# A change to a kernel

A Trainium2 kernel in raw Bass. Each change is traced through the code before it is run; then its result is given, and at the end why.

## The inputs

From the reference program:

~~~python
D_MODEL = 1024
BATCH = 1
SEQ = 512
DEPTH = 1
D_MIX = D_MODEL
N_MIXERS = 4
GROUP_W = D_MIX // N_MIXERS
HEAD_DIM = 64
N_HEADS_G = GROUP_W // HEAD_DIM
SSD_STATE = 128
SSD_CONV = 4
SSD_CHUNK = 128
RWKV_DECAY_LORA = 32
RWKV_A_LORA = 32
RWKV_GATE_LORA = 64
RWKV_GN_EPS = 64e-5
GLA_DK = GROUP_W // 2
GLA_HEAD_K = GLA_DK // N_HEADS_G
GLA_GATE_LORA = 16
GLA_GATE_TAU = 16.0
GLA_CHUNK = 64
MLSTM_CONV = 4
MLSTM_CHUNK = 64
N_EXPERTS = 32
TOP_K = 4
D_EXPERT = D_MODEL
SWIGLU_LIMIT = 7.0
SWIGLU_ALPHA = 1.702
EXPERT_BLOCK = 128
PLE_DIM = 256
DEEPNORM_ALPHA = (2 * DEPTH) ** 0.25
DEEPNORM_BETA = (8 * DEPTH) ** -0.25
LN_EPS = 1e-5
NORM_EPS = 1e-5
SSD_SPLITS = (GROUP_W, GROUP_W, SSD_STATE, SSD_STATE, N_HEADS_G)
RWKV_SPLITS = (GROUP_W, GROUP_W, GROUP_W, RWKV_DECAY_LORA, RWKV_A_LORA, RWKV_GATE_LORA)
GLA_SPLITS = (GLA_DK, GLA_DK, GROUP_W, GLA_GATE_LORA, GROUP_W)
MLSTM_SPLITS = (GROUP_W, GROUP_W, GROUP_W, N_HEADS_G, N_HEADS_G, GROUP_W)
DEPTH_2 = 2
def setup_inputs(seed=0):
    out = dict(first_inputs(seed))
    for name, value in second_inputs(seed + 1).items():
        if name != "x":
            out[name + "_2"] = value
    return out
def setup_inputs(seed=0):
    import zlib
    import numpy as np
    out = dict(_drawn_inputs(seed))
    spreads = {}
    factors = {'mlstm_i_b': 8.0,
     'ln_emb_g_2': 5.235,
     'ln_emb_b_2': 4.945,
     'ret_gn_g_2': 8.0,
     'ln1_g_2': 3.838,
     'ln1_b_2': 3.746,
     'ln2_g_2': 4.088,
     'ln2_b_2': 3.875}
    for name, (base, spread) in spreads.items():
        noise = np.random.default_rng([zlib.crc32(name.encode()), seed]).standard_normal(out[name].shape)
        drawn = base * np.exp(spread * noise) if base else spread * noise
        out[name] = __import__('jax').numpy.asarray(drawn.astype(out[name].dtype))
    for name, factor in factors.items():
        out[name] = (out[name] * factor).astype(out[name].dtype)
    return out
~~~

## The kernel

This version passes the check below. Parts that the changes do not touch are left out, as marked.

~~~python
from contextlib import ExitStack
import concourse.bass as bass
import numpy as np
from concourse import mybir
F32 = mybir.dt.float32
ALU = mybir.AluOpType
ACT = mybir.ActivationFunctionType
AX = mybir.AxisListType
P = 128
D = 1024
KT = D // P
SEQ = 512
TT = SEQ // P
# ... lines 14 to 16 left out
CH = 64
E = 32
TOP = 4
SWIGLU_ALPHA, SWIGLU_LIMIT = 1.702, 7.0
ROWS_B = 96
GROUPS = 3
GROUP = 32
SPLITS = -(-SEQ // ROWS_B)
# ... lines 25 to 32 left out
SLOTS = 6
PIECE = KT * 512
PAD = 3
F_SSD, F_MQK, F_GLA, F_RWKV, F_ROWS = 0, 4, 8, 10, 17
NF = 18
T_Z, T_MV, T_MOG, T_GV, T_GOG = 0, 256, 512, 768, 1024
NT = 1280
META = 16
# ... lines 41 to 54 left out
LAYER_SIGNALS = dict(
    early_slots_free=1, forget_asked=1, forget_given=1, fox_max=30, fox_out=30, fox_out_drained=30, fox_scores=30,
    fox_scores_drained=30, fox_turned=36, fox_turned_drained=36, fox_weights_ready=30, layer_scalar_drained=90,
    layer_scalar_filled=90, layer_scalar_step=29, layer_start=5, layer_vector_drained=135, layer_vector_filled=135,
# ... lines 59 to 73 left out
CONST3 = Layout(before=P, iota=P, split=SPLITS)
# ... lines 75 to 78 left out
ROWS = Layout(ssd_d=H, ssd_g=W, rwkv_g=W, rwkv_b=W, gla_g=W, m_g=W)
# ... lines 80 to 115 left out
    def pool(w, s, t, first=False):
# ... lines 117 to 136 left out
        self.engine, self.own, self.count, self.last = engine, own, {}, None
    def did(self, instruction, sem=None):
        sem = self.own if sem is None else sem
        instruction.then_inc(sem, 1)
        self.count[sem.name] = self.count.get(sem.name, 0) + 1
        self.last = (sem, self.count[sem.name])
        return self.count[sem.name]
    def settle(self):
        self.engine.wait_ge(*self.last)
# ... lines 146 to 150 left out
    def __init__(self, engine, i, own, per, credit, passed=None):
        self.engine, self.i, self.own, self.per, self.credit, self.passed = engine, i, own, per, credit, passed
# ... lines 153 to 157 left out
    def did(self, instruction, sem=None):
        sem = self.own if sem is None else sem
        instruction.then_inc(sem, 1)
        self.count[sem.name] = self.count.get(sem.name, 0) + 1
        assert self.count[sem.name] <= self.per[sem.name]
        self.last = (sem, self.count[sem.name])
    def settle(self):
        self.wait(*self.last)
# ... lines 166 to 170 left out
class TurnRing:
    def __init__(self, psum, first, filled, drained, banks=3):
        self.psum, self.first, self.filled, self.drained, self.banks = psum, first, filled, drained, banks
        self.sent = self.taken = 0
    def bank(self, turn):
        turn.wait(self.drained, self.sent + 1 - self.banks)
        return self.psum[:, self.first + self.sent % self.banks, :]
    def ship(self, turn, matmul):
        turn.did(matmul, self.filled)
        self.sent += 1
        return self.sent
    def take(self, turn):
        self.taken += 1
        turn.wait(self.filled, self.taken)
        return self.psum[:, self.first + (self.taken - 1) % self.banks, :]
class BankRing:
    def __init__(self, psum, first, filled, drained, banks=3):
        self.psum, self.first, self.filled, self.drained, self.banks = psum, first, filled, drained, banks
        self.sent = self.taken = 0
    def bank(self, pe):
        if self.sent >= self.banks:
            pe.wait_ge(self.drained, self.sent - self.banks + 1)
        return self.psum[:, self.first + self.sent % self.banks, :]
    def ship(self, matmul):
        matmul.then_inc(self.filled, 1)
        self.sent += 1
        return self.sent
    def take(self, engine):
        self.taken += 1
        engine.wait_ge(self.filled, self.taken)
        return self.psum[:, self.first + (self.taken - 1) % self.banks, :]
def build(nc, io):
    with ExitStack() as ctx:
        sems = {}
        def sem(name):
            if name not in sems:
                sems[name] = ctx.enter_context(nc.semaphore(name))
            return sems[name]
        def sb(name, words):
            return ctx.enter_context(nc.sbuf_tensor(name, [P, words], F32))
# ... lines 211 to 214 left out
        arena = sb("arena", arena_words)
        psum = ctx.enter_context(nc.psum_tensor("psum", [P, 8, 512], F32))
        used = [0]
        def take(words):
            at = used[0]
            used[0] += words
            assert used[0] <= arena_words, (used[0], arena_words)
            return arena[:, at:at + words]
# ... lines 223 to 225 left out
        rows = take(ROWS.width)
# ... lines 227 to 234 left out
        ones = CONST1(c1, "ones")
# ... lines 236 to 282 left out
        at_mix = at_feat + NF * (PAD + SEQ)
        ffn = y
        x1 = arena[:, at_tok:at_tok + TT * D].rearrange("p (t d) -> p t d", t=TT)
        y_t = arena[:, at_feat:at_feat + KT * SEQ].rearrange("p (k s) -> p k s", k=KT)
        x1_t = arena[:, at_mix:at_mix + KT * SEQ].rearrange("p (k s) -> p k s", k=KT)
        ln_emb = ring[:, (3 + 2) % SLOTS * PIECE + 2 * D:(3 + 2) % SLOTS * PIECE + 4 * D].rearrange("p (k d) -> p k d", k=2)
        ln_par = arena[:, at_mix + KT * SEQ:at_mix + KT * SEQ + 2 * D].rearrange("p (k d) -> p k d", k=2)
        used[0] = at_mix + KT * SEQ + 2 * D
        router_w = take(KT * E).rearrange("p (k e) -> p k e", k=KT)
        router_b = take(E)
        block_expert = take(NB).bitcast(mybir.dt.int32)
        block_count = take(1).bitcast(mybir.dt.int32)
        ln_stats = take(5 * 12).rearrange("p (t s) -> p t s", t=5)
        ln_mean = take(5 * 2).rearrange("p (t s) -> p t s", t=5)
        used[0] = at_feat + KT * SEQ
# ... lines 298 to 312 stand in the diff
        rows_in = take(D)
        xg = take(KT * ROWS_B).rearrange("p (k r) -> p k r", k=KT)
        hid = take(GROUPS * 256).rearrange("p (g n) -> p g n", g=GROUPS)
        hid_t = take(KT * ROWS_B).rearrange("p (k r) -> p k r", k=KT)
        y_out = take(GROUPS * 256).rearrange("p (g n) -> p g n", g=GROUPS)
        assert used[0] <= at_feat + KT * SEQ
        swi = arena[:, at_mix:at_mix + GROUPS * 512].rearrange("p (g n) -> p g n", g=GROUPS)
        sig = arena[:, at_mix + GROUPS * 512:at_mix + GROUPS * 768].rearrange("p (g n) -> p g n", g=GROUPS)
        b_gu = arena[:, at_mix + GROUPS * 768:at_mix + GROUPS * 768 + 512]
        given_rows = ring[:, 0:3 * PIECE].rearrange("p (b n d) -> p b n d", b=3, n=TOP)
        h_t = y_t
        p_t = arena[:, at_mix + 3 * D:at_mix + 3 * D + 2 * SEQ].rearrange("p (k s) -> p k s", k=2)
        ple_gate = arena[:, at_mix:at_mix + TT * 512].rearrange("p (b s) -> p b s", b=TT)
# ... lines 326 to 349 left out
        h2 = arena[:, at_y - D:at_y + TT * D].rearrange("p (t d) -> p t d", t=NT2)
# ... lines 351 to 374 left out
        lv_ring = TurnRing(psum, 0, sem("layer_vector_filled"), sem("layer_vector_drained"))
        la_ring = TurnRing(psum, 3, sem("layer_scalar_filled"), sem("layer_scalar_drained"))
# ... lines 377 to 392 left out
        v_ring = BankRing(psum, 0, sem("vector_bank_filled"), sem("vector_bank_drained"))
        a_ring = BankRing(psum, 3, sem("scalar_bank_filled"), sem("scalar_bank_drained"))
        x_landed, setup_landed = sem("x_landed"), sem("setup_landed")
        landed = [sem(f"weights_landed_{s}") for s in range(SLOTS)]
        dve_step, act_step = sem("vector_step"), sem("scalar_step")
# ... lines 398 to 411 left out
        def _(pe):
# ... lines 413 to 452 left out
            def decayed_attention():
# ... lines 454 to 472 left out
                for g in range(2 * H):
# ... lines 474 to 477 left out
                    for i in range(TT):
# ... lines 479 to 487 left out
                        waiting.append((g * TT + i, v_ring.ship(mm)))
# ... lines 489 to 561 left out
            def rwkv_tile(t):
# ... lines 563 to 614 left out
                for h in range(H):
                    mm = pe.matmul(bank[half[h], h // 2 * P:(h // 2 + 1) * P], r_xau[:, h, 0:HD], r_mt[:, h // 2, 0, h % 2, 1, :], start=True, stop=True,
                                   skip_group_check=True)
# ... lines 618 to 633 left out
                for c in range(2):
# ... lines 635 to 639 left out
                    for f in range(2):
                        pe.matmul(bank[:, f * P:(f + 1) * P], r_gt[:, c, f, :], state[:, f, :], start=(f == 0), stop=False,
                                  skip_group_check=True)
                    for h in range(H):
                        at = h * HD
                        cols_of = slice(h % 2 * HD, (h % 2 + 1) * HD)
                        pe.matmul(bank[half[h], at:at + HD], r_dtok[chunk, h // 2, cols_of], r_xau[chunk, h, HD:P],
                                  start=False, stop=False, skip_group_check=True)
                        mm = pe.matmul(bank[half[h], at:at + HD], r_dtok[chunk, 2 + h // 2, cols_of], v_tok[chunk, t, h * HD:(h + 1) * HD],
                                       start=False, stop=True, skip_group_check=True)
                    v_ring.ship(mm)
                    for f in range(2):
                        mm = pe.matmul(out[chunk, f * P:(f + 1) * P], r_rot[:, f, chunk], state[:, f, :],
                                       start=False, stop=True, skip_group_check=True)
# ... lines 654 to 658 left out
            def transposed_tile(source, t, ready=None):
                if ready is not None:
                    pe.wait_ge(ready, t + 1)
                for half in range(2):
                    bank = a_ring.bank(pe)
                    for k in range(4):
# ... lines 665 to 681 stand in the diff
                        bank = v_ring.bank(pe)
# ... lines 683 to 707 stand in the diff
                for t in range(TT):
                    mm = transpose(bank[0:E, t * P:(t + 1) * P], gates[:, t, :])
                job = v_ring.ship(mm)
# ... lines 711 to 716 left out
            def experts():
                def turn_rows(half):
                    bank = psum[:, TURN_BANK[half], :]
                    for k in range(4):
                        at = (4 * half + k) * P
                        mm = transpose(bank[:, k * ROWS_B:(k + 1) * ROWS_B], rows_in[0:ROWS_B, at:at + P], ROWS_B)
                    return mm
                def gate_up(p, done):
                    w = slot[(3 + p) % SLOTS].rearrange("p k n -> p (k n)").rearrange("p (k n) -> p k n", k=2)
                    for g in range(GROUPS):
                        if p == 0:
                            done(g, None)
                        for kk in range(2):
                            k = 2 * p + kk
                            for j in range(4):
                                mm = pe.matmul(psum[j * GROUP:(j + 1) * GROUP, g, :], xg[:, k, g * GROUP:(g + 1) * GROUP],
                                               w[:, kk, j * 512:(j + 1) * 512], start=(k == 0), stop=(k == KT - 1),
                                               skip_group_check=True)
                        done(g, mm)
                def pick_rows(half):
                    for k in range(4):
                        at = (4 * half + k) * P
                        for t in range(TT):
                            mm = pe.matmul(psum[:, TURN_BANK[half], k * ROWS_B:(k + 1) * ROWS_B], x1[:, t, at:at + P],
                                           first_rows[:, t, :], start=(t == 0), stop=(t == TT - 1), skip_group_check=True)
                    return mm
                pe.wait_ge(a_ring.drained, a_ring.sent)
                pe.wait_ge(sem("first_rows_ready"), 1)
# ... lines 745 to 749 left out
                pe.wait_ge(first_turned, 1)
                def first_used(g, mm):
                    if mm is not None and g == GROUPS - 1:
                        mm.then_inc(piece_used, 1)
                gate_up(0, first_used)
                pe.wait_ge(turn_drained, 1)
                pe.wait_ge(sem("routed"), 2)
                blocks = block_number(pe)
                with pe.Fori(0, blocks) as i:
                    T = Turn(pe, i, None, PER, CREDIT)
                    def used(g, mm):
                        if g == GROUPS - 1:
                            T.did(mm, piece_used)
# ... lines 763 to 791 left out
                    for half in range(2):
                        T.wait(expert_landed[4 + half], 16)
                        w = slot[(7 + half) % SLOTS].rearrange("p k n -> p (k n)").rearrange("p (k n) -> p k n", k=4)
                        for g in range(GROUPS):
                            if half == 0:
                                T.wait(turn_drained, 2 + g)
                            for kk in range(4):
                                k = 4 * half + kk
                                for j in range(4):
                                    mm = pe.matmul(psum[j * GROUP:(j + 1) * GROUP, 3 + g, 0:256], hid_t[:, k, g * GROUP:(g + 1) * GROUP],
                                                   w[:, kk, j * 256:(j + 1) * 256], start=(k == 0), stop=(k == KT - 1),
                                                   skip_group_check=True)
# ... lines 804 to 811 left out
            def gated_embedding():
# ... lines 813 to 815 left out
                turned_job = transposed_tile(ffn, 0, sem("ffn_ready"))
                for t in range(TT):
                    pe.wait_ge(a_ring.drained, turned_job)
                    for half in range(2):
# ... lines 820 to 825 left out
                            mm = pe.matmul(bank, p_t[:, k, t * P:(t + 1) * P], w_proj[:, k * D + half * 512:k * D + (half + 1) * 512],
                                           start=(k == 0), stop=(k == 1))
                        v_ring.ship(mm)
# ... lines 829 to 835 stand in the diff
            def layer(T):
                lv_ring.sent = la_ring.sent = 0
                def weights(n):
# ... lines 839 to 855 left out
                def project():
                    turned(h2, range(0, D, P), sem("layer_start"), 1)
# ... lines 858 to 901 left out
                def retention():
# ... lines 903 to 919 left out
                    for h in range(RH):
                        half = slice(h % 2 * HD, h % 2 * HD + HD)
                        for seg, (i, a, b) in enumerate(SEGMENTS):
# ... lines 923 to 927 left out
                            waiting.append((h, i, a, b, seg, lv_ring.ship(T, mm)))
# ... lines 929 to 931 left out
                def pool():
                    for t in reversed(range(NT2)):
                        n = SIZE[t]
                        bank = lv_ring.bank(T)
                        for g in range(4):
# ... lines 937 to 940 left out
                            if t:
                                m = SIZE[t - 1]
                                before = CONST4(c4, "pool_before" if t > 1 else "pool_meta", g * P, (g + 1) * P)
# ... lines 944 to 1016 left out
                def rows_product(bank, t, tiles, lhs, rhs):
                    for k in range(tiles):
                        if t:
                            mm = pe.matmul(bank[0:SIZE[t], :], lhs(k), rhs(k), start=(k == 0), stop=(k == tiles - 1))
                        else:
                            at = k % 4 * 32
                            mm = pe.matmul(bank[at:at + META, :], lhs(k), rhs(k), start=(k < 4), stop=(k >= tiles - 4),
                                           skip_group_check=True)
# ... lines 1025 to 1034 left out
                def feed_forward():
                    turned(h2, range(0, D, P), sem("mid_ready"))
# ... lines 1037 to 1071 left out
        def _(sp):
# ... lines 1073 to 1079 left out
            for dst, name in SETUP:
                src = io[name]
                part = src.shape[0]
                if name == "rows":
                    sp.dma_start(dst, src.broadcast_to([P, ROWS.width])).then_inc(setup_landed, 16)
# ... lines 1085 to 1112 left out
            sp.dma_start(x1, io["x"]).then_inc(sem("x_rows_landed"), 16)
            sp.dma_start(ln_par, io["ln1"].broadcast_to([P, 2 * D])).then_inc(sem("ln_landed"), 16)
            sp.dma_start(router_w, io["router_w"]).then_inc(sem("router_landed"), 16)
            sp.dma_start(router_b, io["router_b"].broadcast_to([P, E])).then_inc(sem("router_landed"), 16)
            sp.dma_start(c3, io["const3"]).then_inc(sem("router_landed"), 16)
            sp.dma_start(b_down[0:E, :], io["b_down"]).then_inc(sem("router_landed"), 16)
            for k in (4, 5):
                sp.wait_ge(*slot_free[3 + k])
                sp.dma_start(expert_slot(k), expert_source(0, k)).then_inc(expert_landed[k], 16)
            def load_bias(e):
                sp.dma_start(b_gu, io["b_gu"][bass.ds(e, 1), :, :].rearrange("o p n -> (o p) n")).then_inc(bias_landed, 16)
            sp.wait_ge(sem("routed"), 2)
            sp.dma_start(p_t, io["p_t"]).then_inc(sem("p_landed"), 16)
            load_bias(0)
            blocks = block_number(sp)
            def expert_of(n):
                return sp.value_load(block_expert[0:1, n], min_val=0, max_val=E - 1)
            def load_expert(e, k):
# ... lines 1131 to 1134 left out
            with sp.Fori(1, blocks) as i:
# ... lines 1136 to 1142 left out
                after = expert_of(bass.ds(i + 1, 1))
                sp.wait_ge(piece_used, i * USED + 3)
                load_expert(after, 0)
# ... lines 1146 to 1160 left out
            sp.dma_start(ln_par, io["ln2"].broadcast_to([P, 2 * D])).then_inc(sem("ln_landed"), 16)
            sp.dma_start(ln_emb, io["ln_emb"].broadcast_to([P, 2 * D])).then_inc(sem("ln_landed"), 16)
            sp.dma_start(h2[0:META, 0, :], io["meta"]).then_inc(sem("meta_landed"), 16)
            with sp.Fori(0, LAYERS) as i:
# ... lines 1165 to 1176 left out
                T.wait(sem("layer_start"), NT2)
# ... lines 1178 to 1181 left out
                sp.dma_start(rows2, io["rows2"][bass.ds(i, 1), :].broadcast_to([P, ROWS2.width])).then_inc(params, 16)
# ... lines 1183 to 1191 left out
                sp.dma_start(ln_par2, io["ln_mid"][bass.ds(i, 1), :].broadcast_to([P, 2 * D])).then_inc(sem("layer_ln_landed"), 16)
# ... lines 1193 to 1195 left out
                sp.dma_start(ln_par2, io["ln_end"][bass.ds(i, 1), :].broadcast_to([P, 2 * D])).then_inc(sem("layer_ln_landed"), 16)
                for n in range(W_DOWN, LAYER_PIECES):
                    load_piece3(n)
            sp.wait_ge(sem("layer_start"), NT2 * (1 + LAYERS))
            sp.dma_start(io["out"].rearrange("(t p) d -> p t d", p=P), h2[:, 1:, :]).then_inc(out_landed, 16)
            sp.wait_ge(out_landed, 16)
        @block.gpsimd
        def _(pool):
            pool.memset(y[:, TT - 1, :], 0.0).then_inc(sem("zeros_ready"), 1)
            pool.wait_ge(sem("zeros_landed"), 16)
            pool.wait_ge(sem("x1_ready"), TT)
            pool.wait_ge(sem("dest_ready"), 1)
            for t in range(TT):
                for n in range(TOP):
                    at = TOP * t + n
                    pool.indirect_dma_start(x_sorted, bass.IndirectOffsetOnAxis(ap=dest[:, at:at + 1], axis=0),
                                            x1[:, t, :], None).then_inc(sem("scattered"), 16)
# ... lines 1213 to 1222 left out
        def _(act):
# ... lines 1224 to 1245 left out
            def gates():
# ... lines 1247 to 1265 left out
            def rows_root(S, t, parts=P):
                root(S, ln_mean[0:parts, t, 1:2])
# ... lines 1268 to 1321 left out
            def transposed_tile(out, t):
                for half in range(2):
                    bank = a_ring.take(act)
                    A.did(act.copy(out[:, 4 * half:4 * half + 4, t * P:(t + 1) * P], bank.rearrange("p (k s) -> p k s", k=4)),
                          a_ring.drained)
            def route():
                act.wait_ge(sem("gate_asked"), 1)
                A.did(act.activation(gate4[:, :, 0:TOP], gate4[:, :, 0:TOP], ACT.Exp), sem("gate_given"))
            def experts():
                def rows_out(half, turn_done):
                    turn_done(act.copy(xg[:, 4 * half:4 * half + 4, :],
                                       psum[:, TURN_BANK[half], 0:4 * ROWS_B].rearrange("p (k r) -> p k r", k=4)))
                for half in range(2):
                    act.wait_ge(turn_filled, half + 1)
                    rows_out(half, lambda ins: A.did(ins, turn_drained if half else first_turned))
                act.wait_ge(sem("scattered"), 16 * TT * TOP)
                act.dma_start(rows_in[0:ROWS_B, :], x_sorted[ROWS_B:2 * ROWS_B, :]).then_inc(rows_landed, 16)
                act.wait_ge(sem("routed"), 2)
                blocks = block_number(act)
                act.sem_inc(y_drained, GROUPS)
                with act.Fori(0, blocks) as i:
                    T = Turn(act, i, None, PER, CREDIT)
                    for g in range(GROUPS):
                        T.wait(swish_asked, g + 1)
# ... lines 1346 to 1348 left out
                    act.dma_start(rows_in[0:ROWS_B, :], x_sorted[bass.ds((i + 2) * ROWS_B, ROWS_B), :]).then_inc(rows_landed, 16)
                    for g in range(GROUPS):
                        T.wait(turn_filled, 3 + g)
                        bank = psum[:, TURN_BANK[2 + g], 0:256].rearrange("p (c j r) -> p c j r", c=2, j=4)
# ... lines 1353 to 1355 left out
                    for g in range(GROUPS):
                        T.wait(y_filled, g + 1)
                        T.did(act.copy(y_out[:, g, :], psum[:, 3 + g, 0:256]), y_drained)
                    T.wait(y_drained, GROUPS)
                    for j in range(4):
                        dst = y_sorted[bass.ds(i * ROWS_B, ROWS_B), j * 256:(j + 1) * 256].rearrange("(g r) n -> r g n", g=GROUPS)
# ... lines 1362 to 1369 stand in the diff
                    for half in range(2):
                        n = 2 * t + half
                        bank = a_ring.take(act)
# ... lines 1373 to 1375 left out
                        mark["ple_gates"].append(a_ring.taken)
                        if half == 0 and t + 1 < TT:
                            transposed_tile(h_t, t + 1)
                    rows_root(A, t)
                    rows_root(A, t)
            for t in range(TT):
                transposed_tile(y_t, t)
            rows_root(A, 0)
            for t in range(1, TT):
                rows_root(A, t)
                transposed_tile(x1_t, t - 1)
            transposed_tile(x1_t, TT - 1)
            route()
            experts()
            gated_embedding()
            def layer(T):
# ... lines 1392 to 1415 left out
                def forget_gate():
# ... lines 1417 to 1421 left out
                    T.did(act.activation(f_row[0:FH, 1, :], f_row[0:FH, 1, :], ACT.Ln, bias=ones[0:FH, 0:1]), sem("forget_given"))
                def forget():
# ... lines 1424 to 1443 left out
                    for h in range(FH):
                        for i in range(NT2):
# ... lines 1446 to 1449 left out
                            waiting.append((i, n))
# ... lines 1451 to 1479 left out
        def _(dve):
            V = Steps(dve, dve_step)
            V.roots = 0
            def then(ins, s=None):
                V.did(ins, s)
                V.settle()
# ... lines 1486 to 1532 left out
            def decayed_attention():
# ... lines 1534 to 1552 left out
                def collect(g):
# ... lines 1554 to 1557 left out
                    if m == 0:
                        V.did(dve.scalar_tensor_tensor(y[:, :, h * HD:(h + 1) * HD], xs_tok[:, :, h * HD:(h + 1) * HD],
                                                       ROWS(rows, "ssd_d", h, h + 1), acc, ALU.mult, ALU.add), sums_drained)
                    else:
# ... lines 1562 to 1567 left out
                        V.did(dve.tensor_tensor(y[:, :, 3 * W + h * HD:3 * W + (h + 1) * HD], acc,
                                                den.rearrange("p (t o) -> p t o", o=1).broadcast_to([P, TT, HD]), ALU.mult), sums_drained)
# ... lines 1570 to 1617 left out
            def gla():
# ... lines 1619 to 1632 left out
                c3 = gla_cum.rearrange("p (c s) -> p c s", s=CH)
# ... lines 1634 to 1743 left out
            def rwkv_tile(t):
# ... lines 1745 to 1810 left out
                V.did(dve.tensor_copy(y[:, t, W:2 * W], psum[:, 6 + t % 2, 0:W]), sem("rwkv_out_drained"))
# ... lines 1812 to 1821 left out
            then(dve.tensor_tensor(heads_of(norm_tmp.rearrange("p (t w) -> p t w", t=TT), H), heads_of(v_tok, H),
                                   r_bonus.rearrange("p t (h o) -> p t h o", o=1).broadcast_to([P, TT, H, HD]), ALU.mult))
            then(dve.tensor_tensor(yr, yr, norm_tmp.rearrange("p (t w) -> p t w", t=TT), ALU.add))
            then(dve.tensor_tensor(yr, yr, g_tok, ALU.mult), sem("mixed"))
            def norm_rows(S, row, t, par, ready=None, parts=P):
                stats, mean, deviation = ln_stats[0:parts, t, :], ln_mean[0:parts, t, 0:1], ln_mean[0:parts, t, 1:2]
                S.settle()
                for half in range(2):
                    S.did(dve.bn_stats(stats[:, half * 6:half * 6 + 6], row[:, half * 512:(half + 1) * 512]))
                S.settle()
                S.hold()
                S.did(dve.bn_aggr(ln_mean[0:parts, t, :], stats), variance_ready)
                S.settle()
                S.roots += 1
                S.did(dve.scalar_tensor_tensor(row, row, mean, par[0:parts, 0, :], ALU.subtract, ALU.mult))
                S.wait(root_ready, S.roots)
                S.did(dve.reciprocal(deviation, deviation))
                S.settle()
                S.did(dve.scalar_tensor_tensor(row, row, deviation, par[0:parts, 1, :], ALU.mult, ALU.add), ready)
            def mix_out():
                dve.wait_ge(sem("x_rows_landed"), 16)
                dve.wait_ge(sem("ln_landed"), 16)
                for half in range(2):
                    part = slice(half * 512, (half + 1) * 512)
                    for t in range(TT):
                        bank = v_ring.take(dve)
# ... lines 1848 to 1861 stand in the diff
                then(dve.tensor_reduce(blocks_of.rearrange("p (e o) -> p e o", o=1), passed, AX.X, ALU.add))
                then(dve.tensor_scalar(blocks_of[:, 0:1], blocks_of[:, 0:1], 1.0, None, ALU.max))
                then(dve.tensor_tensor_scan(blocks_end, ones[:, 0:E], blocks_of, 0.0, ALU.mult, ALU.add))
                then(dve.tensor_tensor(base_of, blocks_end, blocks_of, ALU.subtract))
                then(dve.scalar_tensor_tensor(pos, base_of.rearrange("p (o e) -> p o e", o=1).broadcast_to([P, TT, E]), float(ROWS_B), pos,
                                              ALU.mult, ALU.add))
# ... lines 1868 to 1877 stand in the diff
                                       iota[:, 0:NB].rearrange("p (n o) -> p n o", o=1).broadcast_to([P, NB, E]), ALU.is_le))
# ... lines 1879 to 1914 stand in the diff
                for t in range(TT):
                    for half in range(2):
                        part = slice(half * 512, (half + 1) * 512)
                        bank = v_ring.take(dve)
                        V.did(dve.scalar_tensor_tensor(ffn[:, t, part], x1[:, t, part], ALPHA1, bank, ALU.mult, ALU.add), v_ring.drained)
                V.settle()
            def experts():
# ... lines 1922 to 1924 left out
                with dve.Fori(0, blocks) as i:
                    T = Turn(dve, i, own, per, CREDIT)
                    def bias_and_clip(g):
                        gate, up = swi[:, g, 0:256], swi[:, g, 256:512]
                        T.wait(gu_filled, g + 1)
                        T.did(dve.tensor_tensor(swi[:, g, :], psum[:, g, :], b_gu, ALU.add), gu_drained)
# ... lines 1931 to 1940 left out
                    T.did(dve.tensor_copy(xg[:, 0:4, :], psum[:, TURN_BANK[0], 0:4 * ROWS_B].rearrange("p (k r) -> p k r", k=4)),
# ... lines 1942 to 1947 left out
                    weigh_up(1)
                    weigh_up(2)
# ... lines 1950 to 1955 stand in the diff
                    for n in range(TOP):
                        then(dve.scalar_tensor_tensor(ffn[:, t, :], given_rows[:, t % 3, n, :], gate_of[t][n], ffn[:, t, :],
# ... lines 1958 to 1966 stand in the diff
                        bank = v_ring.take(dve)
                        dve.wait_ge(a_ring.drained, mark["ple_gates"][n])
# ... lines 1969 to 1971 left out
                    norm_rows(V, ffn[:, t, :], t, ln_par)
                    norm_rows(V, ffn[:, t, :], t, ln_emb, sem("layer_start"))
            mix_out()
            route()
# ... lines 1976 to 1978 left out
            def layer(T):
                lv_ring.taken = 0
                def then(ins, s=None):
                    T.did(ins, s)
                    T.settle()
# ... lines 1984 to 2088 left out
                def forget():
# ... lines 2090 to 2103 left out
                    for h in range(FH):
# ... lines 2105 to 2110 left out
                        for i in range(NT2):
# ... lines 2112 to 2123 left out
                            then(dve.tensor_reduce(row_max[0:m, n % 4:n % 4 + 1], p, AX.X, ALU.max, negate=True), sem("fox_max"))
                            waiting.append((h, i, n))
# ... lines 2126 to 2129 left out
                def add_rows(nth, normed, half_done=None):
                    for half in range(2):
                        for t in range(NT2):
                            m, part = SIZE[t], slice(half * 512, (half + 1) * 512)
                            bank = lv_ring.take(T)
                            rows = h2[0:m, t, part]
# ... lines 2136 to 2162 left out
                add_rows(2, sem("layer_start"), sem("early_slots_free"))
# ... lines 2164 to 2183 left out
def layout_block1(a):
# ... lines 2185 to 2191 left out
    rows = np.zeros((D, P), np.float32)
# ... lines 2193 to 2214 left out
    rows = [np.asarray(a[key]).reshape(-1) for key in
# ... lines 2216 to 2246 left out
        pieces.append(units(np.concatenate([part[n] for n in ("qr", "kr", "vr", "gr", "u", "vf", "qf", "kf")], 1)))
# ... lines 2248 to 2284 left out
~~~

## The check

Each version is built for the chip and then run in the instruction-level simulator with its race detector on. The run must end, and the outputs must be finite and agree with the reference within bounds. A version can fail by a data race, a semaphore race, a deadlock, NaN or inf, wrong values, a read of memory that it has not written, or a refusal by the build. The simulator fills memory that was never written with NaN and refuses most reads of bytes that still belong to an earlier tile.

## Change 1, to the kernel above

~~~diff
--- before.py
+++ after.py
@@ -298,15 +298,17 @@
         c3 = take(CONST3.width)
         b_down = take(D)
         chosen, spread = (take(TT * TOP * E).rearrange("p (t n e) -> p t n e", t=TT, n=TOP) for _ in range(2))
-        gates, assigned, logits, pos = (take(TT * E).rearrange("p (t e) -> p t e", t=TT) for _ in range(4))
+        gates, assigned, logits = (take(TT * E).rearrange("p (t e) -> p t e", t=TT) for _ in range(3))
+        pos_counts = take((TT + 1) * E)
+        pos, counts = pos_counts[:, 0:TT * E].rearrange("p (t e) -> p t e", t=TT), pos_counts[:, TT * E:]
+        picked, first_at = take(TT * TOP).rearrange("p (t n) -> p t n", t=TT), take(TT)
         gates_t = take(SEQ)
         top, top_i, gate4 = (take(TT * 8).rearrange("p (t e) -> p t e", t=TT) for _ in range(3))
         dest = take(TT * TOP).bitcast(mybir.dt.int32)
-        counts, blocks_of, blocks_end, base_of = (take(E) for _ in range(4))
+        blocks_of, blocks_end, base_of = (take(E) for _ in range(3))
         sums = take(TT)
         dest_f, expert_f = take(TT * TOP), take(NB)
         over = arena[:, at_mix:at_mix + NB * E]
-        first_of = arena[:, at_mix:at_mix + TT * TOP * ROWS_B].rearrange("p (t n r) -> p t n r", t=TT, n=TOP)
         first_rows = arena[:, at_mix + NB * E:at_mix + NB * E + TT * ROWS_B].rearrange("p (t r) -> p t r", t=TT)
         assert used[0] <= at_mix
         used[0] = at_feat
@@ -665,17 +667,26 @@
                         mm = transpose(bank[:, k * P:(k + 1) * P], source[:, t, (4 * half + k) * P:(4 * half + k + 1) * P])
                     job = a_ring.ship(mm)
                 return job
-            def route_tile(t):
-                pe.wait_ge(a_ring.drained, transposed_tile(x1, t, sem("x1_ready")))
+            def router(t, turned_job):
+                pe.wait_ge(a_ring.drained, turned_job)
                 for k in range(KT):
                     mm = pe.matmul(psum[:, 7, t * E:(t + 1) * E], x1_t[:, k, t * P:(t + 1) * P], router_w[:, k, :],
                                    start=(k == 0), stop=(k == KT - 1), skip_group_check=True)
                 mm.then_inc(sem("logits_filled"), 1)
+            def place(t):
+                pe.wait_ge(sem("assigned_ready"), t + 1)
+                after = assigned[:, t:t + 1, :].broadcast_to([P, TT - t, E])
+                pe.matmul(psum[:, 6, (t + 1) * E:(TT + 1) * E], ones, after, start=(t == 0), stop=False, skip_group_check=True)
+                mm = pe.matmul(psum[:, 6, t * E:(t + 1) * E], CONST3(c3, "before"), assigned[:, t, :], start=False, stop=True,
+                               skip_group_check=True)
+                if t == TT - 1:
+                    mm.then_inc(sem("placed"), 1)
             def mix_out():
                 pe.wait_ge(sem("mixed"), 1)
                 for t in range(TT):
                     job = transposed_tile(y, t)
                 pe.wait_ge(a_ring.drained, job)
+                jobs = []
                 for half in range(2):
                     w = piece(7 + half)
                     for t in range(TT):
@@ -683,25 +694,19 @@
                         for k in range(KT):
                             mm = pe.matmul(bank, y_t[:, k, t * P:(t + 1) * P], w[:, k, :], start=(k == 0), stop=(k == KT - 1))
                         slot_free[7 + half] = (v_ring.filled, v_ring.ship(mm))
-                        if half == 1 and t == 1:
-                            pe.wait_ge(sem("router_landed"), 16 * 4)
                         if half == 1 and t >= 1:
-                            route_tile(t - 1)
-                route_tile(TT - 1)
-            def route():
-                before = CONST3(c3, "before")
-                routed = sem("routed")
-                pe.wait_ge(routed, 1)
-                bank = v_ring.bank(pe)
-                for t in range(TT):
-                    for u in range(t + 1):
-                        mm = pe.matmul(bank[:, t * E:(t + 1) * E], before if u == t else ones, assigned[:, u, :],
-                                       start=(u == 0), stop=(u == t), skip_group_check=True)
-                v_ring.ship(mm)
-                bank = v_ring.bank(pe)
-                for t in range(TT):
-                    mm = pe.matmul(bank[:, 0:E], ones, assigned[:, t, :], start=(t == 0), stop=(t == TT - 1))
-                v_ring.ship(mm)
+                            jobs.append(transposed_tile(x1, t - 1, sem("x1_ready")))
+                        if half == 1 and t >= 2:
+                            if t == 2:
+                                pe.wait_ge(sem("router_landed"), 16 * 4)
+                            router(t - 2, jobs[t - 2])
+                router(2, jobs[2])
+                place(0)
+                jobs.append(transposed_tile(x1, 3, sem("x1_ready")))
+                place(1)
+                router(3, jobs[3])
+                for t in (2, 3):
+                    place(t)
             def down_bias():
                 pe.wait_ge(sem("gates_ready"), 1)
                 bank = v_ring.bank(pe)
@@ -829,7 +834,6 @@
                         if half == 0 and t + 1 < TT:
                             turned_job = transposed_tile(ffn, t + 1, sem("ffn_ready"))
             mix_out()
-            route()
             experts()
             down_bias()
             gated_embedding()
@@ -1362,8 +1366,8 @@
                         act.dma_start(dst, y_out[j * GROUP:(j + 1) * GROUP, :, :]).then_inc(y_stored, 16)
                 act.wait_ge(y_stored, blocks * 64 + 64)
                 act.sem_inc(sem("all_stored"), 1)
+                rows_root(A, 0, META)
             def gated_embedding():
-                rows_root(A, 0, META)
                 mark["ple_gates"] = []
                 transposed_tile(h_t, 0)
                 for t in range(TT):
@@ -1848,14 +1852,30 @@
                         V.did(dve.scalar_tensor_tensor(x1[:, t, part], x1[:, t, part], ALPHA1, bank, ALU.mult, ALU.add), v_ring.drained)
                         if half == 1:
                             norm_rows(V, x1[:, t, :], t, ln_par, sem("x1_ready"))
-                V.settle()
-            def find_rows():
+                        if half == 1 and t == 2:
+                            dve.wait_ge(sem("router_landed"), 16 * 4)
+                            choose(0)
+                for t in (1, 2, 3):
+                    choose(t)
+            def choose(t):
+                dve.wait_ge(sem("logits_filled"), t + 1)
+                then(dve.tensor_tensor(logits[:, t, :], psum[:, 7, t * E:(t + 1) * E], router_b, ALU.add))
+                then(dve.max(top[:, t, :], logits[:, t, :]))
+                then(dve.max_index(top_i[:, t, :].bitcast(mybir.dt.uint32), top[:, t, :], logits[:, t, :]))
+                then(dve.tensor_copy(picked[:, t, :], top_i[:, t, 0:TOP].bitcast(mybir.dt.uint32)))
+                experts_of = CONST3(c3, "iota")[:, 0:E].rearrange("p (o e) -> p o e", o=1).broadcast_to([P, TOP, E])
+                then(dve.tensor_tensor(chosen[:, t], experts_of, picked[:, t, :].rearrange("p (n o) -> p n o", o=1).broadcast_to([P, TOP, E]),
+                                       ALU.is_equal))
+                then(dve.tensor_reduce(assigned[:, t, :], chosen[:, t].rearrange("p n e -> p e n"), AX.X, ALU.add), sem("assigned_ready"))
+            def route():
                 iota = CONST3(c3, "iota")
                 routed = sem("routed")
-                bank = v_ring.take(dve)
-                V.did(dve.tensor_copy(pos.rearrange("p t e -> p (t e)"), bank[:, 0:TT * E]), v_ring.drained)
-                bank = v_ring.take(dve)
-                then(dve.tensor_copy(counts, bank[:, 0:E]), v_ring.drained)
+                dve.wait_ge(sem("placed"), 1)
+                then(dve.tensor_copy(pos_counts, psum[:, 6, 0:(TT + 1) * E]))
+                first = first_at.rearrange("p (t o) -> p t o", o=1)
+                then(dve.scalar_tensor_tensor(first, assigned[:, :, 0:1], -1024.0, pos[:, :, 0:1], ALU.mult, ALU.add))
+                then(dve.scalar_tensor_tensor(first_rows, iota[:, 0:ROWS_B].rearrange("p (o r) -> p o r", o=1).broadcast_to([P, TT, ROWS_B]),
+                                              -1024.0, first.broadcast_to([P, TT, ROWS_B]), ALU.add, ALU.is_equal), sem("first_rows_ready"))
                 passed = over[:, 0:E * SPLITS].rearrange("p (e m) -> p e m", e=E)
                 then(dve.tensor_tensor(passed, counts.rearrange("p (e o) -> p e o", o=1).broadcast_to([P, E, SPLITS]),
                                        CONST3(c3, "split").rearrange("p (o m) -> p o m", o=1).broadcast_to([P, E, SPLITS]), ALU.is_gt))
@@ -1868,10 +1888,6 @@
                 then(dve.tensor_tensor(spread, chosen, pos.rearrange("p t (o e) -> p t o e", o=1).broadcast_to([P, TT, TOP, E]), ALU.mult))
                 then(dve.tensor_reduce(dest_f.rearrange("p (t n) -> p t n", t=TT), spread, AX.X, ALU.add))
                 V.did(dve.tensor_copy(dest, dest_f), sem("dest_ready"))
-                rows = iota[:, 0:ROWS_B].rearrange("p (o u r) -> p o u r", o=1, u=1).broadcast_to([P, TT, TOP, ROWS_B])
-                to = dest_f.rearrange("p (t n o) -> p t n o", t=TT, o=1).broadcast_to([P, TT, TOP, ROWS_B])
-                then(dve.tensor_tensor(first_of, rows, to, ALU.is_equal))
-                then(dve.tensor_reduce(first_rows, first_of.rearrange("p t n r -> p t r n"), AX.X, ALU.add), sem("first_rows_ready"))
                 V.did(dve.tensor_copy(block_count, blocks_end[:, E - 1:E]))
                 ended = over.rearrange("p (n e) -> p n e", n=NB)
                 then(dve.tensor_tensor(ended, blocks_end.rearrange("p (o e) -> p o e", o=1).broadcast_to([P, NB, E]),
@@ -1879,36 +1895,15 @@
                 then(dve.tensor_reduce(expert_f.rearrange("p (n o) -> p n o", o=1), ended, AX.X, ALU.add))
                 then(dve.tensor_scalar(expert_f, expert_f, float(E - 1), None, ALU.min))
                 then(dve.tensor_copy(block_expert, expert_f), routed)
-            def route():
-                iota = CONST3(c3, "iota")
-                routed = sem("routed")
-                def each_slot(v):
-                    return v.rearrange("p t (n o) -> p t n o", o=1).broadcast_to([P, TT, TOP, E])
-                def over_slots(v):
-                    return v.rearrange("p t n e -> p t e n")
-                dve.wait_ge(sem("router_landed"), 16 * 4)
-                dve.wait_ge(sem("logits_filled"), TT)
-                then(dve.tensor_tensor(logits, psum[:, 7, 0:TT * E].rearrange("p (t e) -> p t e", t=TT),
-                                       router_b.rearrange("p (o e) -> p o e", o=1).broadcast_to([P, TT, E]), ALU.add))
-                for t in range(TT):
-                    V.did(dve.max(top[:, t, :], logits[:, t, :]))
-                V.settle()
-                for t in range(TT):
-                    V.did(dve.max_index(top_i[:, t, :].bitcast(mybir.dt.uint32), top[:, t, :], logits[:, t, :]))
                 then(dve.tensor_tensor(gate4[:, :, 0:TOP], top[:, :, 0:TOP], top[:, :, 0:1].broadcast_to([P, TT, TOP]), ALU.subtract),
                      sem("gate_asked"))
-                then(dve.tensor_copy(top, top_i.bitcast(mybir.dt.uint32)))
-                then(dve.tensor_tensor(chosen, iota[:, 0:E].rearrange("p (o u e) -> p o u e", o=1, u=1).broadcast_to([P, TT, TOP, E]),
-                                       each_slot(top[:, :, 0:TOP]), ALU.is_equal))
-                then(dve.tensor_reduce(assigned, over_slots(chosen), AX.X, ALU.add), routed)
-                find_rows()
                 dve.wait_ge(sem("gate_given"), 1)
                 then(dve.tensor_reduce(sums.rearrange("p (t o) -> p t o", o=1), gate4[:, :, 0:TOP], AX.X, ALU.add))
                 then(dve.reciprocal(sums, sums))
                 then(dve.tensor_tensor(gate4[:, :, 0:TOP], gate4[:, :, 0:TOP],
                                        sums.rearrange("p (t o) -> p t o", o=1).broadcast_to([P, TT, TOP]), ALU.mult))
-                then(dve.tensor_tensor(spread, chosen, each_slot(gate4[:, :, 0:TOP]), ALU.mult))
-                then(dve.tensor_reduce(gates, over_slots(spread), AX.X, ALU.add), sem("gates_ready"))
+                then(dve.tensor_tensor(spread, chosen, gate4[:, :, 0:TOP].rearrange("p t (n o) -> p t n o", o=1).broadcast_to([P, TT, TOP, E]), ALU.mult))
+                then(dve.tensor_reduce(gates, spread.rearrange("p t n e -> p t e n"), AX.X, ALU.add), sem("gates_ready"))
             def down_bias():
                 bank = v_ring.take(dve)
                 then(dve.tensor_copy(gates_t[0:E, :], bank[0:E, :]), v_ring.drained)
@@ -1950,6 +1945,9 @@
                     T.settle()
                     assert T.count[own.name] == per[own.name]
                 down_bias()
+                dve.wait_ge(sem("ln_landed"), 48)
+                dve.wait_ge(sem("meta_landed"), 16)
+                norm_rows(V, h2[0:META, 0, :], 0, ln_emb, sem("layer_start"), META)
                 gate_of = [[gate4[:, t, n:n + 1] for n in range(TOP)] for t in range(TT)]
                 for t in range(TT):
                     dve.wait_ge(sem(f"given_rows_landed_{t}"), 16 * TOP)
@@ -1958,9 +1956,6 @@
                                                       ALU.mult, ALU.add), sem("ffn_ready") if n == TOP - 1 else None)
                 dve.sem_inc(sem("early_slots_free"), 1)
             def gated_embedding():
-                dve.wait_ge(sem("ln_landed"), 48)
-                dve.wait_ge(sem("meta_landed"), 16)
-                norm_rows(V, h2[0:META, 0, :], 0, ln_emb, sem("layer_start"), META)
                 for t in range(TT):
                     for half in range(2):
                         n, part = 2 * t + half, slice(half * 512, (half + 1) * 512)
~~~

### Trace

1. Hunks in order.
- Arena: `pos_counts` (160 words) replaces `pos` and `counts`. `picked` (16) and `first_at` (4) are added and `first_of` is dropped.
- PE: `route_tile` becomes `router`, which writes bank 7. `place` writes bank 6, waits on `assigned_ready` and signals `placed`. `mix_out` interleaves both, and PE `route` is removed with its wait `routed >= 1` and two `v_ring` ships.
- PE calls: `route()` is dropped.
- ACT: `rows_root(A, 0, META)` moves to the end of `experts`.
- DVE: `choose(t)` works per tile. `route` now reads bank 6 and computes `first_rows` from `first_at`. The old `route` body with `then(... assigned ..., routed)` goes, and the gate arithmetic moves to the end.
- DVE: the meta norm moves between `down_bias()` and the given-rows sum.

2. Space and layout. The old `pos` plus `counts` took 128 + 32 words and `pos_counts` takes 160, so growth is 20 words, or 80 bytes per partition. The assert `used[0] <= at_mix` guards it. The total is not formed here, but the growth is small.

3. Are the sums in bank 6 right? `place(0)` runs `ones` over cols 32..160 with `start=True`: 4 broadcast copies of 32, matching 128 output columns. This clears the bank's bits. The `before` matmul on cols 0..32 has `start=False` with clear bits, so it overwrites. `place(1)` adds `ones` to 64..160 and `before` to 32..64, whose bits are set by `place(0)`. `place(3)` adds `ones` to 128..160 and `before` to 96..128. Columns 128..160 then hold all four tiles' totals, which is `counts`. The Trainium skill's page "PSUM — Partial Sum Buffer" says a start clears bits over the whole bank × quadrants and later writes add or overwrite per bit. Only one start occurs here, so the values hold. The `counts` columns never see `stop=True`, but that page says the last flag has no observable effect. DVE reads after `placed`, which is attached to the last matmul.

4. Who used bank 6 before? `psum[:, 6 + t % 2, 0:W]` is copied by DVE in `rwkv_tile`, and `mixed` follows on DVE after later settled steps. PE waits `mixed >= 1` at the top of `mix_out`. Closed.

5. Can the new interleaving hang in `mix_out`? At half 1, PE at t=1 transposes x1 tile 0 (`x1_ready >= 1`). At t=2 it transposes tile 1 and runs `router(0)`. At t=3 it transposes tile 2 and runs `router(1)`. DVE runs `choose(0)` after the norm of t=2, needing `logits_filled >= 1`; the t=2 bank was shipped before `router(0)`, so it arrives. ACT's order is roots 0, 1, copy 0, root 2, copy 1, root 3, copy 2, copy 3. `router(2)` needs copy 2, which follows root 3, which follows DVE's `choose(0)` and the t=3 stats. `place(0)` needs `assigned_ready` 1. Tile 3's transpose needs `x1_ready` 4. `place(1)` needs `choose(1)`, which needs logits 2. `router(3)` then feeds `choose(3)`. No cycle.

6. Is bank 7 shared between engines? `choose(0)` reads `psum[:, 7, 0:32]` after `logits_filled >= 1`. `router(1)` writes `psum[:, 7, 32:64]` after `x1_ready >= 3`, which DVE raises before it starts `choose(0)`. PE waits for nothing that follows that read. The same holds for `choose(1)` against `router(2)`, and for `choose(2)` against `router(3)`, since `place(1)` covers only the first two reads. The old code waited `logits_filled >= TT` before its one read. The skill's PSUM page says a TensorE write and a VectorE read in one bank × quadrant collide even at disjoint columns. This is a possible collision depending on timing; the columns themselves are disjoint.

7. Is `first_rows` still right? For an assigned token of expert 0, `first = pos - 1024`, and `iota - 1024 == first` marks `iota == pos`. For an unassigned token `first >= 0`, while `iota - 1024 < 0`, so there is no match. `pos` is read before `base_of` is added, and expert 0's base is 0. `first_rows` starts NB*E words past `at_mix`, outside `over`. Both overlap `x1_t`, whose last PE read in `router(3)` precedes `placed`. Values agree.

8. Operands of `choose`: `max` and `max_index` write `top` and `top_i` for the tile, and `picked` is written from `top_i` before `chosen` reads it; each goes through `then`, which settles. `top` is no longer overwritten by indices, so the later `gate4` subtraction reads logits correctly.

9. Ring counts: PE loses two ships and DVE loses two takes, so `v_ring` stays balanced. `gate_asked`, `gate_given` and `gates_ready` keep one increment each.

10. Which increments of `routed` remain? Before: `then(dve.tensor_reduce(assigned, ...), routed)` took it 0 to 1, and `then(dve.tensor_copy(block_expert, expert_f), routed)` took it 1 to 2. After: the reduction of each tile signals `sem("assigned_ready")`, reaching 4 on a different semaphore. `dest` signals `dest_ready`, `first_rows` signals `first_rows_ready`, the `block_count` copy signals only `vector_step`. Only the `block_expert` copy signals `routed`, once: 0 to 1.

11. Were the waits lowered? The diff removes PE's `pe.wait_ge(routed, 1)` only. Unchanged are `pe.wait_ge(sem("routed"), 2)` after `gate_up(0, first_used)`, `sp.wait_ge(sem("routed"), 2)` before `load_bias(0)`, and `act.wait_ge(sem("routed"), 2)` before `block_number(act)`. Could an unseen line supply the second increment? In the passing code the threshold 2 has to mean that `block_expert` is written, and the two DVE increments account for both units exactly. No added line supplies one.

12. Consequence: DVE finishes `route` and raises `routed` to 1. PE, SP and ACT each stop at a wait for 2. DVE's expert loop holds waits on `gu_filled` and bias data, which come from the stopped engines. No engine can raise the value.

13. The moved meta norm and its root: ACT issues `rows_root` after `all_stored`, before `transposed_tile(h_t, 0)`, and DVE does the meta norm before tile 0, so their order agrees. It is never reached.

14. Ranking: the bank 7 overlap in step 6 is earlier in time but depends on timing. The missing increment is certain on every schedule. The forecast is a hang with `routed` at 1 against waits for 2.

Verdict before the run: it deadlocks (chance of passing: 4 in 100).

### Result

The version failed with a data race.

~~~text
PsumBankConflict: PSUM bank conflict (core 0): PE WRITE(psum) and the earlier DVE READ(psum) both use PSUM bank 7, partitions 0-31, and nothing orders them: the earlier instruction is DVE instruction #520 and engine PE is only synchronized with DVE instructions through #519.
Prior Instruction I-7900 : DVE TensorTensor wait:S[logits_filled]>=1 out=[dt.float32@arena_set+19143:[[28600, 128], [1, 32]]] in=[dt.float32@psum_set+3584:[[4096, 128], [1, 32]], dt.float32@arena_set+28151:[[28600, 128], [1, 32]]] op=AluOpType.add  update:S[vector_step]++1
Current Instruction I-1605 :  PE Matmult wait:S[scalar_bank_drained]>=34 out=[dt.float32@psum_set+3616:[[4096, 128], [1, 32]]] in=[dt.float32@arena_set+27895:[[28600, 128], [1, 32]], dt.float32@arena_set+21879:[[28600, 128], [1, 128]]] start_tensor_calc=True stop_tensor_calc=False tile_size=(128, 128) tile_position=(0, 0) 
~~~

## Trying a fix

Step 6 found it: I-7900, DVE #520, is `choose(0)` reading offset 3584; I-1605 is `router(1)` writing offset 3616, both bank 7. PE, synchronized through #519, must wait for each choice. Step 10's missing `routed` increment also needs restoring.

~~~diff
--- before.py
+++ after.py
@@ -670,4 +670,6 @@
             def router(t, turned_job):
                 pe.wait_ge(a_ring.drained, turned_job)
+                if t:
+                    pe.wait_ge(sem("assigned_ready"), t)
                 for k in range(KT):
                     mm = pe.matmul(psum[:, 7, t * E:(t + 1) * E], x1_t[:, k, t * P:(t + 1) * P], router_w[:, k, :],
@@ -1889,5 +1891,5 @@
                 then(dve.tensor_reduce(dest_f.rearrange("p (t n) -> p t n", t=TT), spread, AX.X, ALU.add))
                 V.did(dve.tensor_copy(dest, dest_f), sem("dest_ready"))
-                V.did(dve.tensor_copy(block_count, blocks_end[:, E - 1:E]))
+                V.did(dve.tensor_copy(block_count, blocks_end[:, E - 1:E]), routed)
                 ended = over.rearrange("p (n e) -> p n e", n=NB)
                 then(dve.tensor_tensor(ended, blocks_end.rearrange("p (o e) -> p o e", o=1).broadcast_to([P, NB, E]),
~~~

`router(t)` now follows `choose(t - 1)`, which needs only earlier logits, so bank 7 alternates between PE and DVE without a cycle. `routed` reaches 2 from the `block_count` and `block_expert` copies, and every printed wait counts both. Remaining risks are the moved meta norm against left-out SP waits, the reused expert banks, and the `counts` columns without a `stop`. Passing is more likely than not. Chance of passing: 77 in 100.

The patched version passed the check.

The run confirms both hunks together; neither was tested alone, nor was the patched version run on a chip. It cures the conflict but over-orders: `assigned_ready` follows five DVE instructions after the bank 7 read, and none of the five touches PSUM. "must wait for each choice" is false: the logits read suffices. "needs only earlier logits" is false: `choose(0)` also waits for `router_landed`. Lowering the three printed waits on `routed` to 1 could replace its restored increment, if no left-out line waits for 2.

## Why change 1 failed

The Trainium skill's PSUM page says that two engines need ordering per bank and quadrant, even at disjoint columns; overlap in time raises `PSUM_COLLISION` (status 1004) and can return wrong read data. In the original kernel `logits_filled >= TT` preceded the only read. For the second fault, a wait for at least 2 cannot end when the printed lines raise the semaphore once.

The trace in hindsight. Step 6 found the exact pair. Step 14 then went wrong: "earlier in time but depends on timing". The checker objects to missing ordering and does not need the accesses to overlap, so the conflict is present however the engines are timed. `router(1)` also precedes PE's wait on `routed` and depends on none of the other waits on it, so the conflict is met first. Step 6's phrase "a possible collision depending on timing" describes harm on a chip, not the checker's test.

Steps 10 to 12 named a second fault: one increment of `routed` against three waits for 2. The count is right from the printed lines, though that hang was not run.

To carry over. When one read after all matmuls becomes a read per tile, check each read against the next tile's matmul in the same PSUM bank and quadrant, disjoint columns included. An unordered pair that the program reaches before a certain hang is what this checker reports first.
